# A change to a kernel

A Trainium2 kernel in raw Bass. Each change is traced through the code before it is run; then its result is given, and at the end why.

## The inputs

From the reference program:

~~~python
D_MODEL = 1024
BATCH = 1
SEQ = 1024
DEPTH = 1
MIX_WIDTH = D_MODEL
HEAD_GROUP_DIM = 64
MLA_HEADS = 8
MLA_NOPE_DIM = 64
MLA_ROPE_DIM = 32
MLA_V_DIM = HEAD_GROUP_DIM
MLA_Q_RANK = 256
MLA_KV_RANK = 128
ROPE_THETA = 10000.0
Q_BLOCK = 128
HYENA_CHANNELS = MIX_WIDTH - MLA_HEADS * MLA_V_DIM
HYENA_GROUPS = HYENA_CHANNELS // HEAD_GROUP_DIM
HYENA_ORDER = 2
SHORT_CONV = 3
FILTER_BANDS = 16
FILTER_EMB = 2 * FILTER_BANDS + 1
FILTER_HIDDEN = 64
DECAY_TARGET = 1e-2
FAST_DECAY_PCT = 0.3
SLOW_DECAY_PCT = 1.5
MAX_DECAY = math.log(DECAY_TARGET) / FAST_DECAY_PCT
MIN_DECAY = math.log(DECAY_TARGET) / SLOW_DECAY_PCT
N_GROUPS = MLA_HEADS + HYENA_GROUPS
IN_COLS = MLA_Q_RANK + MLA_KV_RANK + MLA_ROPE_DIM + (HYENA_ORDER + 1) * HYENA_CHANNELS
IN_SPLITS = (MLA_Q_RANK, MLA_Q_RANK + MLA_KV_RANK, MLA_Q_RANK + MLA_KV_RANK + MLA_ROPE_DIM)
FFN_HIDDEN = 2816
FFN_RES = 0.5
EPS = 1e-6
kernel_name = 'hymba_mla_hyena_macaron'
~~~

The reference program's inputs, by name, type and shape:

~~~text
x: float32 [1, 1024, 1024]
ffn1_norm_g: float32 [1, 1024]
ffn1_w_gate: float32 [1, 1024, 2816]
ffn1_w_up: float32 [1, 1024, 2816]
ffn1_w_down: float32 [1, 2816, 1024]
mix_norm_g: float32 [1, 1024]
w_in: float32 [1, 1024, 1952]
q_norm_g: float32 [1, 256]
w_uq: float32 [1, 256, 768]
kv_norm_g: float32 [1, 128]
w_ukv: float32 [1, 128, 1024]
hyena_conv_w: float32 [1, 3, 1536]
hyena_conv_b: float32 [1, 1536]
filt_w1: float32 [1, 33, 64]
filt_b1: float32 [1, 64]
filt_w2: float32 [1, 64, 64]
filt_b2: float32 [1, 64]
filt_w3: float32 [1, 64, 2048]
filt_freq: float32 [1, 64]
hyena_d: float32 [1, 2, 512]
head_norm_g: float32 [1, 1024]
w_out: float32 [1, 1024, 1024]
ffn2_norm_g: float32 [1, 1024]
ffn2_w_gate: float32 [1, 1024, 2816]
ffn2_w_up: float32 [1, 1024, 2816]
ffn2_w_down: float32 [1, 2816, 1024]
final_norm_g: float32 [1024]
~~~

## The kernel

This version passes the check below. Parts that the changes do not touch are left out, as marked.

~~~python
import math
from contextlib import ExitStack
import numpy as np
import concourse.bass as bass
import concourse.mybir as mybir
F32 = mybir.dt.float32
F32R = mybir.dt.float32r
ACT = mybir.ActivationFunctionType
ALU = mybir.AluOpType
AXX = mybir.AxisListType.X
P = 128
SEQ = 1024
D = 1024
KT = D // P
TT = SEQ // P
HALF = 512
# ... lines 17 to 19 left out
HEADS, NOPE, VD = 8, 64, 64
QK = NOPE + ROPE
C = 512
# ... lines 23 to 25 left out
WT = SEQ // 2 // P
GROUPS = 16
IN_COLS = Q_RANK + KV_RANK + ROPE + 3 * C
ds = bass.ds
def by_two(eng, start, end):
    return eng.Fori(start, end - 1, 2)
# ... lines 32 to 69 left out
class Chip:
# ... lines 71 to 76 left out
    def at(self, name, kb, shape, dtype=F32):
        return self.nc.alloc_sbuf_tensor_at(name, shape, dtype, offset=self.main + int(kb * 1024))
# ... lines 79 to 93 left out
    def bank(self, n, rows=P, cols=HALF):
        return self.ps[0:rows, n * HALF:n * HALF + cols]
    def pair(self, n, rows=P):
        return self.ps[0:rows, n * 2 * HALF:(n + 1) * 2 * HALF]
def three_pass(nc, outs, w_hi, w_lo, x_hi, x_lo, start, stop):
    for n, out in enumerate(outs):
        nc.tensor.matmul(out, w_hi, x_hi[n], start=start, stop=False)
        nc.tensor.matmul(out, w_hi, x_lo[n], start=False, stop=False)
# ... lines 102 to 106 left out
class FeatureSplit:
    def __init__(self, chip, tag, src, gain, hi, lo, squares_kb, slots, root_kb, pair, added=KT - 2):
        self.added_tiles, self.sums = added, 1 + KT - added
        self.nc, self.chip, self.src, self.gain, self.hi, self.lo, self.pair = chip.nc, chip, src, gain, hi, lo, pair
# ... lines 111 to 114 left out
        self.squared, self.added = chip.sem(f"{tag}_squared"), chip.sem(f"{tag}_squares_added")
        self.summed = chip.sem(f"{tag}_summed")
        self.rooted, self.rstd_ready = chip.sem(f"{tag}_rooted"), chip.sem(f"{tag}_rstd_ready")
# ... lines 118 to 121 left out
    def round(self, act, k):
        self.nc.scalar.activation(self.hi[:, k, :], self.src[:, k, :], ACT.Copy,
                                  scale=self.gain[:, k:k + 1]).then_inc(self.hi_ready, 1)
    def slot(self, k):
        return self.squares[:, 0 if k == 0 else 1 + (k - 1) % (self.slots - 1), :]
    def square(self, act, k, src_ready, count):
        act.wait_ge(src_ready, count)
        before = k - (self.slots - 1)
        if before >= self.added_tiles:
            act.wait_ge(self.summed, before - self.added_tiles + 2)
        elif before >= 1:
            act.wait_ge(self.added, before)
        self.nc.scalar.activation(self.slot(k), self.src[:, k, :], ACT.Square).then_inc(self.squared, 1)
    def vector(self, dve, k):
        dve.wait_ge(self.hi_ready, k + 1)
        self.nc.vector.scalar_tensor_tensor(out=self.lo[:, k, :], in0=self.src[:, k, :], scalar=self.gain[:, k:k + 1],
                                            in1=self.hi[:, k, :].bitcast(F32), op0=ALU.mult,
                                            op1=ALU.subtract).then_inc(self.lo_ready, 1)
    def gpsimd(self, pool):
        for k in range(1, self.added_tiles):
            pool.wait_ge(self.squared, k + 1)
# ... lines 143 to 151 stand in the diff
            for n in range(2):
                last = self.nc.tensor.matmul(self.chip.bank(2 * self.pair + n), self.chip.ones[:, :],
                                             self.slot(k)[:, n * HALF:(n + 1) * HALF],
                                             start=(k == 0), stop=(k == KT - 1))
            last.then_inc(self.summed, 1)
    def root_of_mean(self, act):
        act.wait_ge(self.summed, self.sums)
        self.nc.scalar.activation(self.rstd[:, :], self.chip.pair(self.pair), ACT.Sqrt, bias=self.chip.eps[:, 0:1],
                                  scale=1.0 / D).then_inc(self.rooted, 1)
    def invert(self, dve):
        dve.wait_ge(self.rooted, 1)
        self.nc.vector.reciprocal(self.rstd[:, :], self.rstd[:, :]).then_inc(self.rstd_ready, 1)
        dve.wait_ge(self.rstd_ready, 1)
class LatentNorm:
    def __init__(self, chip, tag, src, tiles, gain, squares, root, pair):
        self.nc, self.chip, self.src, self.tiles, self.gain = chip.nc, chip, src, tiles, gain
        self.squares, self.root, self.pair = squares, root, pair
        self.squared, self.summed, self.rooted = (chip.sem(f"{tag}_squared"), chip.sem(f"{tag}_summed"),
                                                  chip.sem(f"{tag}_rooted"))
        self.inverted, self.scaled = chip.sem(f"{tag}_inverted"), chip.sem(f"{tag}_scaled")
    def square(self, act, k):
        self.nc.scalar.activation(self.squares[:, k, :], self.src[:, k, :], ACT.Square).then_inc(self.squared, 1)
    def sum(self, pe):
        for k in range(self.tiles):
            pe.wait_ge(self.squared, k + 1)
            for n in range(2):
                last = self.nc.tensor.matmul(self.chip.bank(2 * self.pair + n), self.chip.ones[:, :],
# ... lines 179 to 181 left out
    def root_of_mean(self, act):
        act.wait_ge(self.summed, 1)
        self.nc.scalar.activation(self.root[:, :], self.chip.pair(self.pair), ACT.Sqrt, bias=self.chip.eps[:, 0:1],
                                  scale=1.0 / (self.tiles * P)).then_inc(self.rooted, 1)
    def invert(self, dve):
        dve.wait_ge(self.rooted, 1)
        self.nc.vector.reciprocal(self.root[:, :], self.root[:, :]).then_inc(self.inverted, 1)
    def scale(self, dve):
        dve.wait_ge(self.inverted, 1)
        for k in range(self.tiles):
            self.nc.vector.scalar_tensor_tensor(out=self.src[:, k, :], in0=self.src[:, k, :], scalar=self.gain[:, k:k + 1],
                                                in1=self.root[:, :], op0=ALU.mult, op1=ALU.mult).then_inc(self.scaled, 1)
def filters_block(chip, dram, xT, norm, ffn, columns):
    nc = chip.nc
    x_in = [chip.at(f"x_in{k}", kb, [P, D]) for k, kb in enumerate((32, 36, 56, 60))]
# ... lines 197 to 201 left out
    w3 = chip.at("f_w3", 160, [HID, 2, 2, C])
    w3_mix = chip.at("f_w3_mix", 168, [HID, 2, 2, C])
    decay = chip.at("f_decay", 180, [P, TT, C])
    skip = chip.at("f_skip", 196, [P, 2, C])
    tap_hi = chip.at("f_tap_hi", 64, [P, 2, TT, C], F32R)
    tap_lo = chip.at("f_tap_lo", 96, [P, 2, TT, C], F32R)
    table = [chip.at(f"f_table{s}", 128 + 8 * s, [P, TT // 2, 2, 2, P], F32R) for s in range(4)]
    mixd = [chip.at(f"f_mixd{s}", 40 + 4 * s, [P, 2, C]) for s in range(2)]
# ... lines 210 to 215 stand in the diff
    s = chip.sem
    x_loaded, x_turned, x_copied = [s(f"x_loaded{k}") for k in range(4)], s("x_turned"), s("x_copied")
    loaded, w3_loaded, skip_loaded, decay_loaded = s("f_loaded"), s("f_w3_loaded"), s("f_skip_loaded"), s("f_decay_loaded")
    linear, step, sine, w3_mixed = s("f_linear"), s("f_step"), s("f_sine"), s("f_w3_mixed")
    h2t_ready, taps_out, mixed, edge = s("f_h2t_ready"), s("f_taps_out"), s("f_mixed"), s("f_edge")
    hi_ready, lo_ready, absed, mag_ready, mag_summed = (s("f_hi_ready"), s("f_lo_ready"), s("f_absed"),
# ... lines 222 to 231 stand in the diff
    big = float(1.5 * 2 ** 23)
    c1 = 6.28125
    c2 = math.floor((2.0 * math.pi - c1) * 2 ** 20) / 2 ** 20
    c3 = 2.0 * math.pi - c1 - c2
    pi = 3.1415925
    def tap_tiles(eng, tile):
        tile(0, 0)
        tile(1, 1)
        with by_two(eng, 2, TT) as i:
            tile(i, 0)
            tile(i + 1, 1)
    def at_tile(t, i):
        return t[:, :, i, :] if isinstance(i, int) else t[:, :, ds(i, 1), :].rearrange("p a b c -> p a (b c)")
    def later(o, i, k=1):
        return bool(o) or not isinstance(i, int) or i >= k
    with nc.Block() as block:
        @block.sync
        def _(sp):
# ... lines 250 to 262 left out
            sp.dma_start(skip[:], dram["hyena_d"].rearrange("o c -> (o c)").partition_broadcast(P)
# ... lines 264 to 269 left out
            sp.wait_ge(norm.summed, norm.sums)
            load_table(2)
            load_table(3)
            for t in range(TILES):
                for n in (2 * t + 4, 2 * t + 5):
                    if n < 2 * UNITS:
                        sp.wait_ge(table_used, n - 3)
# ... lines 277 to 282 left out
                sp.wait_ge(spec_step, SPEC_STEPS * (t + 1))
                sp.dma_start(dram["spectra"][t * P:(t + 1) * P, :], spec[:]).then_inc(spec_stored, 16)
        @block.gpsimd
        def _(pool):
            pool.wait_ge(w3_loaded, 16)
# ... lines 288 to 294 stand in the diff
                    if later(o, i, 2):
                        pool.wait_ge(taps_out, TT * o + i - 1)
                    nc.gpsimd.tensor_copy(h2t[slot][:, :], h2[:, ds(i * P, P)]).then_inc(h2t_ready, 1)
                tap_tiles(pool, turn_slot)
        @block.tensor
        def _(pe):
            pe.wait_ge(loaded, 16 * 6)
            pe.wait_ge(chip.consts_ready, 1)
            for n in range(2):
                last = nc.tensor.matmul(chip.bank(n, HID), chip.fw1[:, :], feat[:, n * HALF:(n + 1) * HALF],
# ... lines 305 to 314 left out
            for i in range(TT):
                turn_x(i)
                if i == 3:
                    pe.wait_ge(sine, 1)
                    for n in range(2):
                        last = nc.tensor.matmul(chip.bank(2 + n, HID), chip.fw2[:, :], h1[:, n * HALF:(n + 1) * HALF],
# ... lines 321 to 327 stand in the diff
                def taps(i, slot, o=o):
                    pe.wait_ge(h2t_ready, TT * o + i + 1)
                    if later(o, i, 2):
                        pe.wait_ge(mixed, TT * o + i - 1)
                    for m in range(2):
                        last = nc.tensor.matmul(chip.bank(2 * slot + m), h2t[slot][:, :], w3_mix[:, o, m, :],
                                                start=True, stop=True)
                    last.then_inc(taps_out, 1)
                def magnitudes(i, slot, first, last, o=o):
                    pe.wait_ge(mag_ready, TT * o + i + 1)
# ... lines 338 to 344 stand in the diff
                taps(2, 0)
                magnitudes(0, 0, True, False)
                taps(3, 1)
                magnitudes(1, 1, False, False)
                with by_two(pe, 4, TT) as i:
                    taps(i, 0)
                    magnitudes(i - 2, 0, False, False)
                    taps(i + 1, 1)
# ... lines 353 to 358 stand in the diff
                    for r in range(2):
# ... lines 360 to 368 stand in the diff
                            for cs in range(2):
                                last = three_pass(nc, [chip.bank(2 * r + cs)], table[n % 4][:, tt, cs, 0, :],
                                                  table[n % 4][:, tt, cs, 1, :], [tap_hi[:, cs, r * (TT // 2) + tt, :]],
                                                  [tap_lo[:, cs, r * (TT // 2) + tt, :]], tt == 0, tt == TT // 2 - 1)
                        last.then_inc(table_used, 1)
        @block.scalar
        def _(act):
            def copy_x(i):
                act.wait_ge(x_turned, i + 1)
                nc.scalar.activation(xT[:, :, i * P:(i + 1) * P], chip.pair(2 + i % 2).rearrange("p (k t) -> p k t", k=KT),
                                     ACT.Copy).then_inc(x_copied, 1)
            def sin_layer(layer):
                act.wait_ge(step, 7 * (layer + 1))
                nc.scalar.activation((h1, h2)[layer][:, :], arg[:, :], ACT.Sin).then_inc(sine, 1)
            for i in range(TT):
                copy_x(i)
# ... lines 385 to 394 stand in the diff
                    act.wait_ge(mixed, u + 1)
                    nc.scalar.activation(at_tile(tap_hi, i), mixd[slot][:, :, :], ACT.Copy).then_inc(hi_ready, 1)
                    if later(o, i, 2):
                        act.wait_ge(mag_ready, u - 1)
                    nc.scalar.activation(absd[slot][:, :, :], mixd[slot][:, :, :], ACT.Abs).then_inc(absed, 1)
# ... lines 400 to 412 stand in the diff
                at = 7 * layer
                dve.wait_ge(linear, layer + 1)
                if layer:
                    dve.wait_ge(sine, 1)
                nc.vector.tensor_scalar(arg[:, :], chip.pair(layer, HID), chip.fcol[:, layer:layer + 1],
                                        chip.fcol[:, 2:3], ALU.add, ALU.mult).then_inc(step, 1)
                dve.wait_ge(step, at + 1)
                nc.vector.tensor_scalar(turn[:, :], arg[:, :], turns, big, ALU.mult, ALU.add).then_inc(step, 1)
                dve.wait_ge(step, at + 2)
                nc.vector.tensor_scalar(turn[:, :], turn[:, :], big, None, ALU.subtract).then_inc(step, 1)
                for k, part in enumerate((c1, c2, c3)):
                    dve.wait_ge(step, at + 3 + k)
                    nc.vector.scalar_tensor_tensor(out=arg[:, :], in0=turn[:, :], scalar=-part, in1=arg[:, :],
                                                   op0=ALU.mult, op1=ALU.add).then_inc(step, 1)
# ... lines 427 to 431 left out
            for o in range(2):
                def mix(i, slot, o=o):
# ... lines 434 to 438 left out
                    dec = decay[:, ds(i, 1), :].to_broadcast([P, 2, C])
                    done = nc.vector.tensor_tensor(mixd[slot][:, :, :], chip.pair(slot).rearrange("p (m c) -> p m c", m=2),
                                                   dec, ALU.mult)
                    if isinstance(i, int) and i == 0:
# ... lines 443 to 445 left out
                        nc.vector.tensor_tensor(first[:, 0, :], first[:, 0, :], first[:, 1, :], ALU.add).then_inc(edge, 1)
                        dve.wait_ge(edge, 3 * o + 2)
                        nc.vector.tensor_scalar(first[:, 0, :], first[:, 0, :], 0.5, None, ALU.mult).then_inc(edge, 1)
# ... lines 449 to 452 left out
                def low(i, slot, o=o):
                    dve.wait_ge(mixed, TT * o + i + 1)
                    dve.wait_ge(hi_ready, TT * o + i + 1)
                    nc.vector.tensor_tensor(at_tile(tap_lo, i), mixd[slot][:, :, :], at_tile(tap_hi, i).bitcast(F32),
                                            ALU.subtract).then_inc(lo_ready, 1)
# ... lines 458 to 467 left out
                with by_two(dve, 2, TT) as i:
# ... lines 469 to 477 left out
                if o == 1:
                    dve.wait_ge(spec_step, SPEC_STEPS * WT)
                nc.vector.reciprocal(rnorm[:, :], chip.bank(7)).then_inc(rnorm_ready, 1)
# ... lines 481 to 503 stand in the diff
    STEPS = FFN // (2 * P)
    def __init__(self, chip, tag, w_gate, w_up, w_down, xT, norm, kb):
        self.chip, self.nc, self.xT, self.norm = chip, chip.nc, xT, norm
# ... lines 507 to 510 left out
        self.wd = [chip.at(f"{tag}_wd{hl}", kb["wd"] + 8 * hl, [P, 2, D], F32R) for hl in range(2)]
        self.gu_raw = [chip.at(f"{tag}_gu_raw{m}", kb["gu_raw"][m], [P, KT, 2 * P]) for m in range(2)]
        self.d_raw = chip.at(f"{tag}_d_raw", kb["d_raw"], [P, 2, D])
        self.h = [[chip.at(f"{tag}_h{g}{hl}", kb["h"] + 16 * g + 8 * hl, [P, 2, SEQ], F32R) for hl in range(2)]
                  for g in range(2)]
        self.wd_last = [chip.at(f"{tag}_wd_last{hl}", kb["wgu"] + 8 * hl, [P, 2, D], F32R) for hl in range(2)]
# ... lines 517 to 525 left out
    def load_gu(self, sp, g, which=(0, 1)):
        for m in which:
            sp.dma_start(self.gu_raw[m][:], self.w_in[m].rearrange("(k p) f -> p k f", p=P)[:, :, ds(g * 2 * P, 2 * P)]
# ... lines 529 to 532 left out
    def round_gu(self, act, g, s, which=(0, 1)):
        for m in which:
# ... lines 535 to 538 left out
            self.nc.scalar.activation(self.wgu[s][m][0][:, :, :], self.gu_raw[m][:, :, s * P:(s + 1) * P],
                                      ACT.Copy).then_inc(self.gu_hi, 1)
    def rest_gu(self, dve, g, s, which=(0, 1)):
        for m in which:
            dve.wait_ge(self.gu_hi, 4 * g + 2 * s + m + 1)
            self.nc.vector.tensor_tensor(self.wgu[s][m][1][:, :, :], self.gu_raw[m][:, :, s * P:(s + 1) * P],
                                         self.wgu[s][m][0][:, :, :].bitcast(F32), ALU.subtract).then_inc(self.gu_ready, 1)
# ... lines 546 to 553 left out
    def run(self, split_here, after=None):
        nc, chip, STEPS, norm = self.nc, self.chip, self.STEPS, self.norm
        x_hi, x_lo, xT = norm.hi, norm.lo, self.xT
# ... lines 557 to 564 left out
        with nc.Block() as block:
# ... lines 566 to 580 left out
            def _(pe):
                def gate_up(g, s):
                    n = 2 * g + s
                    for m in range(2):
# ... lines 585 to 587 left out
                        elif m == 1:
                            pe.wait_ge(norm.rooted, 1)
                        for k in range(KT):
                            if split_here and m == 0 and s == 0 and at_first(g):
                                pe.wait_ge(norm.lo_ready, k + 1)
# ... lines 593 to 623 left out
            def _(act):
                def round_d(g):
# ... lines 626 to 630 left out
                    for a in range(2):
                        nc.scalar.activation(down_weights(g)[0][:, a, :], self.d_raw[:, a, :], ACT.Copy).then_inc(self.d_hi, 1)
                def hidden(g, s, slot):
# ... lines 634 to 640 left out
                    nc.scalar.activation(h_hi, h, ACT.Copy).then_inc(self.h_hi, 1)
                if split_here:
                    self.round_gu(act, 0, 0, (0,))
                    for k in range(KT):
                        if k == KT - 2:
                            act.wait_ge(chip.spec_stored, 16 * 2 * WT)
# ... lines 647 to 677 left out
            def _(dve):
                def rest_d(g):
                    for a in range(2):
                        dve.wait_ge(self.d_hi, 2 * g + a + 1)
                        w_hi, w_lo = down_weights(g)
                        nc.vector.tensor_tensor(w_lo[:, a, :], self.d_raw[:, a, :], w_hi[:, a, :].bitcast(F32),
                                                ALU.subtract).then_inc(self.d_ready, 1)
                def add(g, d):
# ... lines 686 to 688 left out
                    nc.vector.scalar_tensor_tensor(out=xT[:, d, :], in0=chip.pair(2 + d % 2), scalar=0.5,
                                                   in1=xT[:, d, :], op0=ALU.mult, op1=ALU.add).then_inc(self.y_added, 1)
                def scale_gate(g, s, slot):
# ... lines 692 to 695 left out
                    nc.vector.tensor_tensor(self.h_whole[slot][:, s, :], chip.pair(0), norm.rstd[:, :],
                                            ALU.mult).then_inc(self.gate_scaled, 1)
                def make_h(g, s, slot):
# ... lines 699 to 701 left out
                    nc.vector.tensor_tensor(h, h, norm.rstd[:, :], ALU.mult).then_inc(self.silu_scaled, 1)
                    dve.wait_ge(self.silu_scaled, n + 1)
                    dve.wait_ge(self.up_done, n + 1)
                    nc.vector.tensor_tensor(h, h, chip.pair(1), ALU.mult).then_inc(self.h_made, 1)
                def rest_h(g, s, slot):
# ... lines 707 to 709 left out
                    nc.vector.tensor_tensor(self.h[slot][1][:, s, :], self.h_whole[slot][:, s, :], self.h[slot][0][:, s, :].bitcast(F32),
                                            ALU.subtract).then_inc(self.h_ready, 1)
# ... lines 712 to 750 left out
class ColumnWeights:
    def __init__(self, chip, tag, weights, raw_kb, split_kb):
        self.chip, self.nc, self.weights = chip, chip.nc, weights
# ... lines 754 to 758 left out
    def load(self, sp, n, slot, col, cols=P):
        sp.dma_start(self.raw[slot][:, :, 0:cols],
                     self.weights.rearrange("(k p) c -> p k c", p=P)[:, :, ds(col, cols)]).then_inc(self.loaded[slot], 16)
    def round(self, act, n, slot, cols=P):
# ... lines 763 to 765 left out
        self.nc.scalar.activation(self.split[slot][0][:, :, 0:cols], self.raw[slot][:, :, 0:cols], ACT.Copy).then_inc(self.hi, 1)
    def rest(self, dve, n, slot, cols=P):
        dve.wait_ge(self.hi, n + 1)
        self.nc.vector.tensor_tensor(self.split[slot][1][:, :, 0:cols], self.raw[slot][:, :, 0:cols],
                                     self.split[slot][0][:, :, 0:cols].bitcast(F32), ALU.subtract).then_inc(self.ready, 1)
    def product(self, pe, n, slot, outs, x_hi, x_lo, done, cols=P):
# ... lines 772 to 780 left out
        self.norm, self.weights = norm, weights
def mixer_in_block(chip, xT, residual, w, norm, cq, ckv, kr, v_hi, v_lo, gates, conv_w, conv_b, hyena):
    nc = chip.nc
    x_hi, x_lo, rstd = norm.hi, norm.lo, norm.rstd
# ... lines 785 to 947 left out
        self.chip, self.nc, self.dram, self.cq, self.ckv = chip, chip.nc, dram, cq, ckv
# ... lines 949 to 977 left out
class Hyena:
# ... lines 979 to 982 left out
    STEPS, POOL_STEPS = 9, 3
    def __init__(self, chip, dram):
        self.chip, self.nc, self.dram = chip, chip.nc, dram
# ... lines 986 to 993 left out
    def run(self, v_hi, v_lo, gates, after):
        chip, nc, dram, UNITS, STEPS = self.chip, self.nc, self.dram, self.UNITS, self.STEPS
# ... lines 996 to 998 left out
        even = chip.at("y_even", 168, [P, 2, C])
# ... lines 1000 to 1002 left out
        filt_loaded, table_used, even_copied, work_step = (s("y_filt_loaded"), s("y_table_used"), s("y_even_copied"),
# ... lines 1004 to 1011 left out
        with nc.Block() as block:
            @block.sync
            def _(sp):
# ... lines 1015 to 1024 left out
                for n in range(self.SLOTS, 2 * UNITS):
                    sp.wait_ge(table_used, n - self.SLOTS + 1)
                    self.load_table(sp, n)
                    for tile in range(1, 2 * WT):
                        q, wt = divmod(tile - 1, WT)
# ... lines 1030 to 1070 left out
            def _(act):
                def copy_even(n):
                    q, wt = divmod(n, WT)
# ... lines 1074 to 1078 left out
                def round_product(n):
                    q, wt = divmod(n, WT)
# ... lines 1081 to 1117 left out
            def _(dve):
                def op(out, in0, in1, alu):
                    nc.vector.tensor_tensor(out, in0, in1, alu).then_inc(work_step, 1)
                def multiply(n):
                    q, wt = divmod(n, WT)
# ... lines 1123 to 1128 left out
                    odd = chip.pair(1).rearrange("p (a c) -> p a c", a=2)
# ... lines 1130 to 1180 left out
def attention_block(chip, dram, given, kr, attn):
# ... lines 1182 to 1230 left out
    with nc.Block() as block:
# ... lines 1232 to 1263 left out
        def _(pe):
# ... lines 1265 to 1306 left out
            def weigh(h, b, half, slot):
# ... lines 1308 to 1316 left out
                bank = chip.bank(6 + b % 2, VD + 1, 2 * P)
# ... lines 1318 to 1387 left out
        def _(act):
# ... lines 1389 to 1403 left out
            def round_v(h, slot):
                if not (isinstance(h, int) and h < 2):
                    act.wait_ge(weighted, 4 * (h - 1))
                nc.scalar.activation(v_head[slot][0][:, :, 0:VD], v_all[:, :, ds(h * VD, VD)], ACT.Copy).then_inc(v_hi, 1)
            def round_q(h, slot):
                act.wait_ge(q_roped, 3 * (h + 1))
                nc.scalar.activation(q_head[slot][0][:, :], q_row[:, :], ACT.Copy).then_inc(q_hi, 1)
# ... lines 1411 to 1418 left out
            def round_pt(h, t):
# ... lines 1420 to 1423 left out
                for half in range(2):
                    act.wait_ge(turned, 2 * g + half + 1)
                    nc.scalar.activation(pt[b % 2][0][:, 4 * half:4 * half + 4, u * P:(u + 1) * P],
                                         chip.bank(4 + half).rearrange("p (k q) -> p k q", k=4), ACT.Copy).then_inc(pt_hi, 1)
            def copy_out(h, b):
# ... lines 1429 to 1432 left out
                nc.scalar.activation(out_t[b % 2][:, :], chip.bank(6 + b % 2, VD + 1, 2 * P), ACT.Copy).then_inc(out_copied, 1)
            def store_out(h, b):
# ... lines 1435 to 1438 left out
                nc.scalar.activation(dst, src, ACT.Copy).then_inc(out_stored, 1)
# ... lines 1440 to 1442 left out
            for k in range(2):
                nc.scalar.activation(k_head[k][0][R, :], kr[R, :], ACT.Copy).then_inc(rope_hi, 1)
            for i in range(TT):
                act.wait_ge(v_out, i + 1)
                nc.scalar.activation(v_all[:, i, :], chip.bank(4 + i % 4), ACT.Copy).then_inc(v_stored, 1)
# ... lines 1448 to 1483 left out
        def _(dve):
            def rest_w(h, slot):
                dve.wait_ge(w_hi, 2 * h - 1)
                nc.vector.tensor_tensor(wq[slot][1][:, :, :], wq_raw[slot][:, :, :], wq[slot][0][:, :, :].bitcast(F32),
                                        ALU.subtract).then_inc(w_ready, 1)
                dve.wait_ge(w_hi, 2 * h)
                nc.vector.tensor_tensor(wk[slot][1][:, :], wk_raw[slot][:, :], wk[slot][0][:, :].bitcast(F32),
                                        ALU.subtract).then_inc(w_ready, 1)
            dve.wait_ge(ropes_loaded, 32)
            dve.wait_ge(k_swapped, 32)
            nc.vector.tensor_tensor(kr[R, :], kr[R, :], cos_row[R, :], ALU.mult).then_inc(k_rope_step, 1)
            nc.vector.tensor_tensor(swapped[R, :], swapped[R, :], sin_row[R, :], ALU.mult).then_inc(k_rope_step, 1)
            dve.wait_ge(k_rope_step, 2)
            nc.vector.tensor_tensor(kr[R, :], kr[R, :], swapped[R, :], ALU.add).then_inc(k_rope_step, 1)
            dve.wait_ge(k_rope_step, 3)
            for k in range(2):
                dve.wait_ge(rope_hi, k + 1)
                nc.vector.tensor_tensor(k_head[k][1][R, :], kr[R, :], k_head[k][0][R, :].bitcast(F32),
                                        ALU.subtract).then_inc(rope_ready, 1)
            def rest_k(h, slot, pair):
                dve.wait_ge(k_hi, h + 1)
                nc.vector.tensor_tensor(k_head[slot][1][0:NOPE, :], chip.pair(pair, NOPE),
                                        k_head[slot][0][0:NOPE, :].bitcast(F32), ALU.subtract).then_inc(k_ready, 1)
            def rest_q(h, slot):
                dve.wait_ge(q_hi, h + 1)
                nc.vector.tensor_tensor(q_head[slot][1][:, :], q_row[:, :], q_head[slot][0][:, :].bitcast(F32),
                                        ALU.subtract).then_inc(q_ready, 1)
            def row_max(h, t):
# ... lines 1512 to 1518 left out
                nc.vector.tensor_scalar(chip.negmax[:, c], chip.rowmax[:, c], -1.0, None, ALU.mult).then_inc(negmax, 1)
            def rest_pt(h, t):
                g = TT * h + t
                b, u = t // 2, t % 2
                for half in range(2):
                    dve.wait_ge(pt_hi, 2 * g + half + 1)
                    view = [pt[b % 2][k][:, 4 * half:4 * half + 4, u * P:(u + 1) * P] for k in range(2)]
                    nc.vector.tensor_tensor(view[1], chip.bank(4 + half).rearrange("p (k q) -> p k q", k=4),
                                            view[0].bitcast(F32), ALU.subtract).then_inc(pt_ready, 1)
# ... lines 1528 to 1546 left out
def mixer_out_block(chip, dram, w, attn, hyena, xT, norm, ffn):
# ... lines 1548 to 1559 left out
    turned, mix_hi_ready, mix_ready, added = s("o_turned"), s("o_mix_hi_ready"), s("o_mix_ready"), s("o_added")
# ... lines 1561 to 1564 left out
    with nc.Block() as block:
        @block.sync
        def _(sp):
            w.load(sp, 0, 0, 0)
            w.load(sp, 1, 1, P)
            sp.dma_start(xT[:], dram["residual"].rearrange("p (k t) -> p k t", k=KT)).then_inc(x_loaded, 16)
# ... lines 1571 to 1579 left out
        def _(pe):
# ... lines 1581 to 1602 left out
            for n in range(2, CT):
                pe.wait_ge(added, n - 1)
# ... lines 1605 to 1607 left out
        def _(act):
# ... lines 1609 to 1612 left out
            def root(ct):
                act.wait_ge(power_ready, ct + 1)
                eps = {} if ct < CT // 2 else {"bias": chip.eps[:, 0:1]}
                nc.scalar.activation(power[:, ct, :], power[:, ct, :], ACT.Sqrt, scale=1.0 / VD, **eps).then_inc(rooted, 1)
            def round_mix(ct):
                for r in range(2):
                    n = 2 * ct + r
                    act.wait_ge(turned, n + 1)
                    nc.scalar.activation(mix_hi[:, ct, r * HALF:(r + 1) * HALF], chip.bank(4 + n % 4), ACT.Copy,
                                         scale=chip.head_gain[:, ct:ct + 1]).then_inc(mix_hi_ready, 1)
# ... lines 1623 to 1642 left out
        def _(dve):
            weight = attn[:, :, :, VD:VD + 1].rearrange("p i h o -> p i (h o)")
            nc.vector.tensor_tensor(weight2[:, :, :], weight, weight, ALU.mult).then_inc(weight_squared, 1)
            dve.wait_ge(weight_squared, 1)
            def sum_squares(ct):
                dve.wait_ge(squared, ct + 1)
                nc.vector.tensor_reduce(power[:, ct, :], flat(squares[ct % 2]), AXX, ALU.add).then_inc(
                    summed if ct < CT // 2 else power_ready, 1)
                if ct < CT // 2:
                    dve.wait_ge(summed, ct + 1)
                    view = power[:, ct, :].rearrange("p (i h) -> p i h", h=2)
                    nc.vector.scalar_tensor_tensor(out=view, in0=weight2[:, :, 2 * ct:2 * ct + 2], scalar=EPS * VD,
                                                   in1=view, op0=ALU.mult, op1=ALU.add).then_inc(power_ready, 1)
            def normalise(ct):
# ... lines 1657 to 1661 left out
                scale = rstd[:, ct, :].rearrange("p (i h) -> p i h", h=2).unsqueeze(3).to_broadcast([P, TT, 2, VD])
                nc.vector.tensor_tensor(normed[ct % 2][:, :, :, :], heads(ct), scale, ALU.mult).then_inc(normed_ready, 1)
            def mix_low(ct):
                for r in range(2):
# ... lines 1666 to 1668 left out
                    nc.vector.scalar_tensor_tensor(out=mix_lo[:, ct, part], in0=chip.bank(4 + n % 4),
                                                   scalar=chip.head_gain[:, ct:ct + 1], in1=mix_hi[:, ct, part].bitcast(F32),
                                                   op0=ALU.mult, op1=ALU.subtract).then_inc(mix_ready, 1)
# ... lines 1672 to 1680 left out
            def add(n):
                dve.wait_ge(w.used, n + 1)
                view = xT[:, n, :].rearrange("p (t r) -> p r t", r=2)
                nc.vector.tensor_tensor(view, chip.pair(n % 2).rearrange("p (r t) -> p r t", r=2), view,
                                        ALU.add).then_inc(added, 1)
            for n in range(CT):
                add(n)
                if n >= 1:
                    norm.vector(dve, n - 1)
                if n + 2 < CT:
                    w.rest(dve, n + 2, n % 2)
            norm.vector(dve, CT - 1)
def output_block(chip, dram, xT):
# ... lines 1694 to 1715 stand in the diff
                if i >= 4:
                    pe.wait_ge(scaled, i - 3)
                for k in range(KT):
                    at = (i % 4) * 2 * HALF + k * P
                    last = nc.tensor.transpose(chip.ps[:, at:at + P], xT[:, k, i * P:(i + 1) * P], chip.ident[:, :])
                last.then_inc(turned, 1)
        @block.scalar
        def _(act):
            for i in range(TT):
# ... lines 1725 to 1729 left out
                nc.scalar.activation(root[:, i:i + 1], total[:, i:i + 1], ACT.Sqrt, bias=chip.eps[:, 0:1],
                                     scale=1.0 / D).then_inc(rooted, 1)
        @block.vector
        def _(dve):
            dve.wait_ge(gain_loaded, 16)
            for i in range(TT):
# ... lines 1736 to 1744 stand in the diff
        chip = Chip(nc, ctx)
        chip.ident = chip.small("ident", [P, P])
        chip.ones = chip.small("ones", [P, P])
        chip.eps = chip.small("eps", [P, 1])
        gains = {}
        for name, tiles in (("ffn1_norm_g", KT), ("mix_norm_g", KT), ("ffn2_norm_g", KT), ("q_norm_g", 2),
                            ("kv_norm_g", 1), ("head_norm_g", KT)):
            gains[name] = chip.small(f"g_{name}", [P, tiles])
        chip.q_gain, chip.kv_gain, chip.head_gain = gains["q_norm_g"], gains["kv_norm_g"], gains["head_norm_g"]
        conv_w = chip.small("conv_w", [P, 3, HY_TILES])
        conv_b = chip.small("conv_b", [P, HY_TILES])
        chip.fw1 = chip.at("f_w1", 204, [EMB, HID])
        chip.fw2 = chip.at("f_w2", 204.25, [HID, HID])
        chip.fcol = chip.small("fcol", [HID, 3])
        chip.negmax = chip.small("negmax", [P, 2])
        chip.rowmax = chip.small("rowmax", [P, 2])
        chip.o_power = chip.small("o_power", [P, KT, 2 * TT])
        chip.o_rstd = chip.at("o_rstd", 201, [P, KT, 2 * TT])
        chip.o_weight2 = chip.at("o_weight2", 202, [P, TT, HEADS])
        chip.e_total = chip.small("e_total", [P, TT])
        chip.e_root = chip.small("e_root", [P, TT])
        chip.consts_ready = chip.sem("consts_ready")
        filled = chip.sem("filled")
        xT = chip.at("xT", 0, [P, KT, SEQ])
        with nc.Block() as block:
            @block.gpsimd
            def _(pool):
                nc.gpsimd.memset(chip.ident[:, :], 0.0).then_inc(filled, 1)
                nc.gpsimd.memset(chip.ones[:, :], 1.0).then_inc(filled, 1)
                nc.gpsimd.memset(chip.eps[:, :], EPS).then_inc(filled, 1)
                pool.wait_ge(filled, 3)
# ... lines 1776 to 1782 stand in the diff
        w_in = ColumnWeights(chip, "m_w", dram["w_in"], 160, 168)
        columns = [(t, dram[name]) for name, t in gains.items()]
        columns += [(conv_w, dram["hyena_conv_w"]), (conv_b, dram["hyena_conv_b"])]
        filters_block(chip, dram, xT, norm1, ffn1, columns)
        ffn1.run(split_here=True, after=MixerInput(norm2, w_in))
        v_hi, v_lo = (chip.at(f"v_{k}", 16 * n, [P, TT, C], F32R) for n, k in enumerate(("hi", "lo")))
        gates = [chip.at(f"gate{k}", 96 + 16 * k, [P, TT, C]) for k in range(2)]
# ... lines 1790 to 1794 left out
        mixer_in_block(chip, xT, dram["residual"].rearrange("p (k t) -> p k t", k=KT), w_in, norm2, cq, ckv, kr,
# ... lines 1796 to 1802 left out
        norm3 = FeatureSplit(chip, "n3", xT, gains["ffn2_norm_g"], x2_hi, x2_lo, 184, 2, 200, 3)
        ffn2 = Ffn(chip, "f2", dram["ffn2_w_gate"], dram["ffn2_w_up"], dram["ffn2_w_down"], xT, norm3,
                   {"wgu": 32, "h": 64, "gu_raw": (192, 160), "wd": 168, "d_raw": 184})
        mixer_out_block(chip, dram, w_out, attn, gates[1], xT, norm3, ffn2)
        ffn2.run(split_here=False)
        output_block(chip, dram, xT)
INPUTS = ["x", "ffn1_norm_g", "ffn1_w_gate", "ffn1_w_up", "ffn1_w_down", "mix_norm_g", "w_in", "q_norm_g", "w_uq",
# ... lines 1810 to 1818 left out
    arrays, dram = {}, {}
# ... lines 1820 to 1825 left out
        dram[name] = nc.dram_tensor(f"in_{name}", a.shape, F32, kind="ExternalInput").ap()
# ... lines 1827 to 1833 left out
        dram[name] = nc.inline_tensor(a, name=f"c_{name}").ap()
# ... lines 1835 to 1837 left out
~~~

## The check

Each version is built for the chip and then run in the instruction-level simulator with its race detector on. The run must end, and the outputs must be finite and agree with the reference within bounds. A version can fail by a data race, a semaphore race, a deadlock, NaN or inf, wrong values, a read of memory that it has not written, or a refusal by the build. The simulator fills memory that was never written with NaN and refuses most reads of bytes that still belong to an earlier tile.

## Change 1, to the kernel above

~~~diff
--- before.py
+++ after.py
@@ -143,9 +143,9 @@
             if k >= 2:
                 pool.wait_ge(self.added, k - 1)
             self.nc.gpsimd.tensor_tensor(self.slot(0), self.slot(0), self.slot(k), ALU.add).then_inc(self.added, 1)
-    def tensor(self, pe):
-        for k in (0, *range(self.added_tiles, KT)):
-            if k == 0:
+    def tensor(self, pe, tiles=None):
+        for k in tiles or (0, *range(self.added_tiles, KT)):
+            if k == 0 and self.added_tiles > 1:
                 pe.wait_ge(self.added, self.added_tiles - 1)
             else:
                 pe.wait_ge(self.squared, k + 1)
@@ -210,6 +210,7 @@
     absd = [chip.at(f"f_absd{s}", 32 + 4 * s, [P, 2, C]) for s in range(2)]
     mag = [chip.at(f"f_mag{s}", 48 + 2 * s, [P, C]) for s in range(2)]
     even = chip.at("f_even", 52, [P, 2, C])
+    odd = chip.at("f_odd", 36, [P, 2, C])
     spec = chip.at("f_spec", 56, [P, 4, C])
     h2t = [chip.at(f"f_h2t{s}", 160 + 0.5 * s, [HID, P]) for s in range(2)]
     rnorm = chip.at("f_rnorm", 161, [P, C])
@@ -222,10 +223,10 @@
                                                         s("f_mag_ready"), s("f_mag_summed"))
     rnorm_ready, columns_loaded = s("f_rnorm_ready"), s("columns_loaded")
     table_loaded = [s(f"f_table_loaded{k}") for k in range(4)]
-    table_used, even_copied, spec_step, spec_stored = (s("f_table_used"), s("f_even_copied"), s("f_spec_step"),
+    table_used, even_scaled, spec_step, spec_stored = (s("f_table_used"), s("f_even_scaled"), s("f_spec_step"),
                                                        s("f_spec_stored"))
     chip.spec_stored = spec_stored
-    SPEC_STEPS = 5
+    SPEC_STEPS = 4
     UNITS = 2 * WT
     TILES = 2 * WT
     turns = 1.0 / (2.0 * math.pi)
@@ -288,7 +289,6 @@
             nc.gpsimd.tensor_tensor(w3_mix[:, :, 0, :], w3[:, :, 0, :], w3[:, :, 1, :], ALU.add).then_inc(w3_mixed, 1)
             nc.gpsimd.tensor_tensor(w3_mix[:, :, 1, :], w3[:, :, 0, :], w3[:, :, 1, :], ALU.subtract).then_inc(w3_mixed, 1)
             pool.wait_ge(w3_mixed, 2)
-            norm.gpsimd(pool)
             pool.wait_ge(sine, 2)
             for o in range(2):
                 def turn_slot(i, slot, o=o):
@@ -321,7 +321,7 @@
                                                 start=True, stop=True)
                     last.then_inc(linear, 1)
             pe.wait_ge(x_copied, TT)
-            norm.tensor(pe)
+            norm.tensor(pe, range(0, KT // 2))
             pe.wait_ge(w3_mixed, 2)
             pe.wait_ge(step, 14)
             for o in range(2):
@@ -338,7 +338,7 @@
                     nc.tensor.matmul(chip.bank(7), chip.ones[:, :], mag[slot][:, :], start=first,
                                      stop=last).then_inc(mag_summed, 1)
                 if o == 1:
-                    pe.wait_ge(spec_step, SPEC_STEPS * (WT - 1) + 3)
+                    pe.wait_ge(spec_step, SPEC_STEPS * (WT - 1) + 1)
                     pe.wait_ge(rnorm_ready, 1)
                 taps(0, 0)
                 taps(1, 1)
@@ -353,6 +353,8 @@
                     magnitudes(i - 1, 1, False, False)
                 magnitudes(TT - 2, 0, False, False)
                 magnitudes(TT - 1, 1, False, True)
+                if o == 0:
+                    norm.tensor(pe, range(KT // 2, KT))
                 pe.wait_ge(mixed, TT * (o + 1))
                 for wt in range(WT):
                     t = WT * o + wt
@@ -360,9 +362,9 @@
                         n = 2 * t + r
                         pe.wait_ge(table_loaded[n % 4], 16 * (n // 4 + 1))
                         if wt and r == 0:
-                            pe.wait_ge(even_copied, t)
+                            pe.wait_ge(even_scaled, 2 * t - 1)
                         elif wt:
-                            pe.wait_ge(spec_step, SPEC_STEPS * (t - 1) + 3)
+                            pe.wait_ge(spec_step, SPEC_STEPS * (t - 1) + 1)
                         for tt in range(TT // 2):
                             if wt == 0:
                                 pe.wait_ge(lo_ready, TT * o + r * (TT // 2) + tt + 1)
@@ -385,10 +387,9 @@
                 if i == 3:
                     sin_layer(0)
             for k in range(KT):
-                if k == 6:
+                if k == KT // 2:
                     sin_layer(1)
                 norm.square(act, k, x_copied, TT)
-            norm.root_of_mean(act)
             for o in range(2):
                 def tap(i, slot, o=o):
                     u = TT * o + i
@@ -400,13 +401,8 @@
                 if o == 1:
                     act.wait_ge(table_used, UNITS)
                 tap_tiles(act, tap)
-                for wt in range(WT):
-                    t = WT * o + wt
-                    act.wait_ge(table_used, 2 * t + 1)
-                    if t:
-                        act.wait_ge(spec_step, SPEC_STEPS * (t - 1) + 3)
-                    nc.scalar.activation(even[:, :, :], chip.pair(0).rearrange("p (a c) -> p a c", a=2),
-                                         ACT.Copy).then_inc(even_copied, 1)
+                if o == 0:
+                    norm.root_of_mean(act)
         @block.vector
         def _(dve):
             for layer in range(2):
@@ -481,23 +477,27 @@
                 dve.wait_ge(rnorm_ready, o + 1)
                 if o == 0:
                     dve.wait_ge(skip_loaded, 16)
+                scale = rnorm[:, :].unsqueeze(1).to_broadcast([P, 2, C])
                 for wt in range(WT):
                     t = WT * o + wt
                     at = SPEC_STEPS * t
-                    dve.wait_ge(even_copied, t + 1)
+                    dve.wait_ge(table_used, 2 * t + 1)
+                    if t:
+                        dve.wait_ge(spec_step, at)
+                    nc.vector.tensor_tensor(even[:, :, :], chip.pair(0).rearrange("p (a c) -> p a c", a=2), scale,
+                                            ALU.mult).then_inc(even_scaled, 1)
+                    dve.wait_ge(even_scaled, 2 * t + 1)
+                    nc.vector.tensor_tensor(even[:, 0, :], even[:, 0, :], skip[:, o, :], ALU.add).then_inc(even_scaled, 1)
                     dve.wait_ge(table_used, 2 * t + 2)
+                    nc.vector.tensor_tensor(odd[:, :, :], chip.pair(1).rearrange("p (a c) -> p a c", a=2), scale,
+                                            ALU.mult).then_inc(spec_step, 1)
+                    dve.wait_ge(spec_step, at + 1)
+                    dve.wait_ge(even_scaled, 2 * t + 2)
                     if t:
                         dve.wait_ge(spec_stored, 16 * t)
-                    nc.vector.tensor_tensor(spec[:, 0:2, :], even[:, :, :],
-                                            chip.pair(1).rearrange("p (a c) -> p a c", a=2), ALU.add).then_inc(spec_step, 1)
-                    nc.vector.tensor_tensor(spec[:, 2, :], even[:, 0, :], chip.bank(2), ALU.subtract).then_inc(spec_step, 1)
-                    nc.vector.tensor_tensor(spec[:, 3, :], chip.bank(3), even[:, 1, :], ALU.subtract).then_inc(spec_step, 1)
-                    dve.wait_ge(spec_step, at + 3)
-                    nc.vector.tensor_tensor(spec[:, :, :], spec[:, :, :],
-                                            rnorm[:, :].unsqueeze(1).to_broadcast([P, 4, C]), ALU.mult).then_inc(spec_step, 1)
-                    dve.wait_ge(spec_step, at + 4)
-                    nc.vector.tensor_tensor(spec[:, 0:3:2, :], spec[:, 0:3:2, :],
-                                            skip[:, o, :].unsqueeze(1).to_broadcast([P, 2, C]), ALU.add).then_inc(spec_step, 1)
+                    nc.vector.tensor_tensor(spec[:, 0:2, :], even[:, :, :], odd[:, :, :], ALU.add).then_inc(spec_step, 1)
+                    nc.vector.tensor_tensor(spec[:, 2, :], even[:, 0, :], odd[:, 0, :], ALU.subtract).then_inc(spec_step, 1)
+                    nc.vector.tensor_tensor(spec[:, 3, :], odd[:, 1, :], even[:, 1, :], ALU.subtract).then_inc(spec_step, 1)
                     if t == 0:
                         norm.invert(dve)
 class Ffn:
@@ -1694,22 +1694,22 @@
     nc = chip.nc
     gain = chip.at("e_gain", 32, [P, D])
     junk = chip.at("e_junk", 36, [P, D])
-    y = [chip.at(f"e_y{k}", 40 + 4 * k, [P, D]) for k in range(2)]
+    Y = 4
+    y = [chip.at(f"e_y{k}", 40 + 4 * k, [P, D]) for k in range(Y)]
     total, root = chip.e_total, chip.e_root
     s = chip.sem
     gain_loaded, turned, squared, rooted, scaled = (s("e_gain_loaded"), s("e_turned"), s("e_squared"), s("e_rooted"),
                                                     s("e_scaled"))
-    rstd_ready, stored = s("e_rstd_ready"), [s("e_stored0"), s("e_stored1")]
+    rstd_ready, stored = s("e_rstd_ready"), [s(f"e_stored{k}") for k in range(Y)]
     with nc.Block() as block:
         @block.sync
         def _(sp):
             sp.dma_start(gain[:], dram["final_norm_g"].partition_broadcast(P)).then_inc(gain_loaded, 16)
-            with by_two(sp, 0, TT) as i:
-                for a in range(2):
-                    sp.wait_ge(scaled, i + a + 1)
-                    sp.dma_start(dram["out"][ds((i + a) * P, P), :], y[a][:]).then_inc(stored[a], 16)
-            for a in range(2):
-                sp.wait_ge(stored[a], 16 * TT // 2)
+            for i in range(TT):
+                sp.wait_ge(scaled, i + 1)
+                sp.dma_start(dram["out"][i * P:(i + 1) * P, :], y[i % Y][:]).then_inc(stored[i % Y], 16)
+            for a in range(Y):
+                sp.wait_ge(stored[a], 16 * TT // Y)
         @block.tensor
         def _(pe):
             for i in range(TT):
@@ -1736,9 +1736,9 @@
                 dve.wait_ge(rooted, i + 1)
                 nc.vector.reciprocal(root[:, i:i + 1], root[:, i:i + 1]).then_inc(rstd_ready, 1)
                 dve.wait_ge(rstd_ready, i + 1)
-                if i >= 2:
-                    dve.wait_ge(stored[i % 2], 16 * (i // 2))
-                nc.vector.scalar_tensor_tensor(out=y[i % 2][:, :], in0=chip.pair(i % 4), scalar=root[:, i:i + 1],
+                if i >= Y:
+                    dve.wait_ge(stored[i % Y], 16 * (i // Y))
+                nc.vector.scalar_tensor_tensor(out=y[i % Y][:, :], in0=chip.pair(i % 4), scalar=root[:, i:i + 1],
                                                in1=gain[:, :], op0=ALU.mult, op1=ALU.mult).then_inc(scaled, 1)
 def encoder(nc, dram):
     with ExitStack() as ctx:
@@ -1776,7 +1776,7 @@
                 nc.gpsimd.affine_select(out=chip.ident[:, :], in_=chip.ident[:, :], compare_op=ALU.not_equal, fill=1.0,
                                         base=0, pattern=[[-1, P]], channel_multiplier=1).then_inc(chip.consts_ready, 1)
         x_hi, x_lo = (chip.at(f"x_{k}", 32 + 32 * n, [P, KT, SEQ], F32R) for n, k in enumerate(("hi", "lo")))
-        norm1 = FeatureSplit(chip, "n1", xT, gains["ffn1_norm_g"], x_hi, x_lo, 144, 4, 200, 2, added=4)
+        norm1 = FeatureSplit(chip, "n1", xT, gains["ffn1_norm_g"], x_hi, x_lo, 144, 4, 200, 2, added=1)
         ffn1 = Ffn(chip, "f1", dram["ffn1_w_gate"], dram["ffn1_w_up"], dram["ffn1_w_down"], xT, norm1,
                    {"wgu": 96, "h": 128, "d_raw": 160, "gu_raw": (168, 176), "wd": 184})
         norm2 = FeatureSplit(chip, "n2", xT, gains["mix_norm_g"], x_hi, x_lo, 112, 4, 200, 1)
~~~

### Trace

1. The diff, in its order.
 - `FeatureSplit.tensor` gains `tiles`; the `added` wait applies only when `added_tiles > 1`. Semaphores `added`, `squared`, `summed`.
 - New SBUF buffer `odd` at 36 KB, `[P, 2, C]`.
 - `even_copied` becomes `even_scaled`; `SPEC_STEPS` goes from 5 to 4.
 - GpSimd loses `norm.gpsimd(pool)`.
 - PE calls `norm.tensor` twice: tiles 0..3 before the `o` loop, tiles 4..7 after the `o == 0` magnitudes. The waits on the spectra's banks change.
 - ACT moves `sin_layer(1)` to k == 4, moves `root_of_mean` after the `o == 0` taps, and loses the `even` copies.
 - DVE scales `even` and `odd` out of PSUM pairs 0 and 1 and combines them into `spec`.
 - `output_block` goes from two to four `y` buffers and `stored` semaphores, with a Python loop on SP.
 - `norm1` gets `added=1`.

2. Constants of `norm1`. The call passes `144, 4, 200, 2, added=1`, so squares sit at 144 KB, slots = 4, pair = 2, `added_tiles` = 1, and `sums = 1 + KT - added` = 8. `tensor` with `range(0, 4)` and then `range(4, 8)` increments `summed` once per tile: 4 after the first call, 8 after the second. At k = 0 the condition `k == 0 and self.added_tiles > 1` is false, so the else branch waits `squared` >= 1. `start=(k == 0)` and `stop=(k == KT - 1)` still frame a single group. The total of 8 agrees with `root_of_mean` and with SP's `sp.wait_ge(norm.summed, norm.sums)`.

3. Does removing the GpSimd adds leave a missing addend? With `added_tiles` = 1, `range(1, self.added_tiles)` is empty, and all eight squares go through PE. No sum is lost.

4. Slot reuse in `square`: does each wait name a tile that PE sums in time? The slot is 0 for k = 0, otherwise `1 + (k - 1) % 3`: k = 1, 2, 3 use 1, 2, 3; k = 4, 5, 6 use 1, 2, 3; k = 7 uses 1 again.
 The wait uses `before = k - (self.slots - 1)` = k - 3, and when `before >= self.added_tiles` it waits `summed` >= `before - 1 + 2` = before + 1.
 - k = 0..3: before is -3..0, no wait on `summed` or `added`.
 - k = 4: before = 1, needs `summed` >= 2, that is tile 1 summed.
 - k = 5: needs 3. k = 6: needs 4.
 - k = 7: before = 4, needs `summed` >= 5, that is tile 4 summed.
 PE's first call covers tiles 0..3 and brings `summed` to 4. Square 7 therefore needs the first tile of the second call.

5. Can PE reach that second call while ACT stands at square 7? PE's order is `norm.tensor(pe, range(0, KT // 2))`, the waits `w3_mixed` >= 2 and `step` >= 14, then for o = 0 `taps(0, 0)`, `taps(1, 1)`, `taps(2, 0)`, `magnitudes(0, 0, ...)` and so on up to `magnitudes(TT - 1, 1, ...)`, and only then `norm.tensor(pe, range(KT // 2, KT))`.
 The `step` wait is reachable: ACT runs `sin_layer(1)` at k = 4, before the stall, though it needs `step` >= 14, which DVE supplies from `linear` and `sine`.
 `magnitudes(0, 0)` waits `pe.wait_ge(mag_ready, 1)`. Who makes `mag`? The producer's line is left out, but the buffer chain is visible: ACT's `tap` writes `absd[slot]` from `mixd[slot]` with `.then_inc(absed, 1)` and guards its rewrite with `act.wait_ge(mag_ready, u - 1)`, so `mag` is the reduction of `absd`.
 Those `tap` instructions stand in ACT's program after the whole loop `for k in range(KT): ... norm.square(act, k, x_copied, TT)`.

6. Might some route around `mag_ready` exist? DVE's `low` waits `hi_ready` >= i + 1, incremented only by ACT's `tap` as well. On PE, a later `taps(i)` waits `mixed`, and DVE's `mix` needs slots of `mixd` freed by its readers, ACT among them. The wait `mag_ready` >= TT = 8, for the last magnitude, also precedes the second `norm.tensor`; ACT must have produced absolute values for that. No other printed line increments `summed`.
 ACT's queue is in order (the Trainium skill's page on PSUM calls the ScalarE queue strict FIFO), so `tap` cannot overtake the stalled `Square` of k = 7.
 The cycle closes: ACT's square 7 waits on `summed` 5; PE's tile 4 sits behind `magnitudes`, which waits on `mag_ready`; that waits on ACT's `tap`, behind square 7.

7. The passing arrangement had no such cycle: with `added=4`, square 7 needed `4 - 4 + 2` = 2 from `summed`, and PE's single call ran tiles 0, 4, 5, 6, 7 in a row before any taps. The shift of the second half is what creates the dependence.

8. Anything sooner than that stall? Squares at 144 KB overlap tables 2 and 3 (144 and 152), loaded only after `summed` >= 8, never reached. Pair 2 is banks 4 and 5, also used by x transposes, but PE waits `x_copied` >= TT before the sums. Taps use pairs 0 and 1; magnitudes use bank 7. None of these overlap before the stall.

9. Remaining places. `odd` occupies 36 to 40 KB, the bytes of `absd[1]`. For one `o`, its first write follows `table_used`, which follows all magnitudes. For o = 1 the rewrite of `absd[1]` waits `mixed` >= u + 1, issued by DVE after the o = 0 spectra. `even_scaled` counts two per t: PE's 2t - 1 is the PSUM read of t - 1, correct. `spec_step` at 4t + 1 marks the read of pair 1, matching PE's waits. `spec` uses three more steps, so 4t holds.
 The signs of `spec[:, 3, :]` are kept, and skip added to `even` row 0 reaches rows 0 and 2 as before. In `output_block`, four `y` buffers span 40 to 56 KB and each `stored` reaches 32 after two stores; the wait at i = 4 asks 16. These close.

10. Weighing: the cycle of steps 4 to 6 depends on counts only, not on timing, so it occurs on every schedule, before any spectrum is computed. The forecast is a hang in the filters block, with ACT held at the Square of tile 7.

Verdict before the run: it deadlocks (chance of passing: 3 in 100).

### Result

The version deadlocked.

~~~text
DeadlockException: Deadlock detected!
simulate(): machine quiescent with 16 timeline(s) still parked — deadlock:
  Core 0: ACT waits for PE, PE waits for DVE, DVE waits for ACT.
  The program has branches, so an instruction said to be still to come may never run.
  Core 0: ACT is stuck at I-993 (Activation, kernel.py:134): n1_summed (Sem106) is 4 and must be >= 5. PE I-459 (Matmult, kernel.py:153) would add 1, but comes 22 instructions after I-421, where PE is stuck; 3 more instructions would add to it.
  C
~~~

## Trying a fix

Steps 4 to 6 found this: I-993 is tile 7's Square, whose `summed` >= 5 needs PE's tile 4, I-459, still behind I-421. `summed` stands at 4, the first call's total. Tile 4 must be summed before the taps; the split point alone is wrong.

~~~diff
--- before.py
+++ after.py
@@ -322,5 +322,5 @@
                     last.then_inc(linear, 1)
             pe.wait_ge(x_copied, TT)
-            norm.tensor(pe, range(0, KT // 2))
+            norm.tensor(pe, range(0, KT // 2 + 1))
             pe.wait_ge(w3_mixed, 2)
             pe.wait_ge(step, 14)
@@ -355,5 +355,5 @@
                 magnitudes(TT - 1, 1, False, True)
                 if o == 0:
-                    norm.tensor(pe, range(KT // 2, KT))
+                    norm.tensor(pe, range(KT // 2 + 1, KT))
                 pe.wait_ge(mixed, TT * (o + 1))
                 for wt in range(WT):
~~~

The first call now brings `summed` to 5, which frees Square 7 and ACT's taps. Its new wait, `squared` >= 5, stands behind `sin_layer(1)`, whose `step` >= 14 rests on PE's earlier products, so no new cycle arises. The second call adds 3, total 8. The remaining risk is a hidden fault in the spectra, chiefly `odd` sharing 36 KB with `absd[1]`, where ordering rests on DVE's in-order completion. Chance of passing: 85 in 100.

The patched version passed the check.

The run confirms that PE's fifth sum before the taps breaks the cycle; the patched version was not run on a chip. It cures the fault and gives up only the deferral of tile 4: tiles 5, 6 and 7 still follow the o = 0 magnitudes. The sentence that tile 4 must be summed before the taps is too strict: for o = 0 `taps(0, 0)` and `taps(1, 1)` wait only on `h2t_ready`, which needs nothing that ACT issues after square 7, so the sum could also stand right after them (not run). The forecast's reliance on PE's earlier products and on DVE's completion order for `odd` partly rests on left-out lines, and the pass proves neither alone.

## Why change 1 failed

A wait on a slot's reader is sound only if the read it counts lies ahead of all work that depends on the waiter's later instructions. The rule comes from the code's own counts in `slot` and `square`. Before the change, GpSimd's adds met the waits of tiles 4 to 6, and the one PE call before the taps met that of tile 7. A chip would hang too (not run): these are real waits, and the Trainium skill gives ScalarE a strict FIFO queue.

The trace in hindsight. Steps 4 to 6 decided it and hold. Step 5 inferred the maker of `mag` from the `absd` chain, since that line is left out; the message supports the route PE to DVE to ACT without naming the semaphore of I-421.

The closures in step 9 outran the stall, so the deadlock settled none of them. The patched version keeps those lines and passed, which supports them together under this check.

To carry over. When the reads that free a producer's slots move behind other work, as when an accumulation is split into two calls, find for each slot-reuse wait the read that meets it, and check that nothing ahead of that read on its engine depends, directly or through other engines, on what the producer issues after the wait.
